# A change to a kernel

A Trainium2 kernel in raw Bass. Each change is traced through the code before it is run; then its result is given, and at the end why.

## The inputs

From the reference program:

~~~python
D_MODEL = 2048
BATCH = 1
SEQ = 256
DEPTH = 1
S5_WIDTH = D_MODEL // 2
S5_GROUP = 16
S5_GROUPS = S5_WIDTH // S5_GROUP
S5_STATE = 64
S5_DT_MIN = 0.001
S5_DT_MAX = 0.1
DN_HEADS = 8
DN_DK = 128
DN_DV = 128
DN_QK_WIDTH = DN_HEADS * DN_DK
DN_V_WIDTH = DN_HEADS * DN_DV
DN_CONV = 4
DN_CHUNK = 64
DN_DT_MIN = 0.001
DN_DT_MAX = 0.1
FFN_DIM = 5632
FFN_CONV = 3
NORM_EPS = 1e-6
OFF_U = S5_WIDTH
OFF_QKV = OFF_U + 2 * DN_QK_WIDTH + DN_V_WIDTH
OFF_Z = OFF_QKV + DN_V_WIDTH
OFF_BETA = OFF_Z + DN_HEADS
OFF_ALPHA = OFF_BETA + DN_HEADS
OFF_GS = OFF_ALPHA + D_MODEL
N_IN = OFF_GS + D_MODEL
SPLITS = [OFF_U, OFF_QKV, OFF_Z, OFF_BETA, OFF_ALPHA, OFF_GS]
GRID_W = 64
CTX_LEN = 256
D_MIX = D_MODEL
D_ATTN = D_MIX // 2
D_RWKV = D_MIX - D_ATTN
HEAD_DIM = 64
N_HEADS_A = D_ATTN // HEAD_DIM
N_KV_HEADS = 4
GQA_GROUP = N_HEADS_A // N_KV_HEADS
WINDOW = 128
BLOCK = 128
BAND = BLOCK + 2 * WINDOW
ROPE_BASE = 10000.0
RWKV_HEAD = 64
N_HEADS_R = D_RWKV // RWKV_HEAD
def setup_inputs(seed=0):
    out = dict(first_inputs(seed))
    for name, value in second_inputs(seed + 1).items():
        if name != "x":
            out[name + "_2"] = value
    return out
def setup_inputs(seed=0):
    import zlib
    import numpy as np
    out = dict(_drawn_inputs(seed))
    spreads = {}
    factors = {'mix_norm_w': 4.271,
     's5_log_dt': 38.352,
     's5_a_re': 64.0,
     's5_a_im': 38.128,
     's5_b_re': 52.584,
     's5_b_im': 54.912,
     's5_c_re': 53.32,
     's5_c_im': 53.736,
     'dn_norm_w': 8.0,
     'ffn_norm_w': 3.855,
     'final_norm_w': 2.742,
     'ada_b_2': 2.781,
     'norm1_g_2': 5.249,
     'norm2_g_2': 26.113,
     'attn_sink_2': 8.0,
     'w_up_2': 13.557,
     'k_k_2': 200.0,
     'k_a_2': 5.173,
     'lnx_g_2': 172.43,
     'lnx_b_2': 200.0,
     'w0_2': 3.664}
    for name, (base, spread) in spreads.items():
        noise = np.random.default_rng([zlib.crc32(name.encode()), seed]).standard_normal(out[name].shape)
        drawn = base * np.exp(spread * noise) if base else spread * noise
        out[name] = jnp.asarray(drawn.astype(out[name].dtype))
    for name, factor in factors.items():
        out[name] = (out[name] * factor).astype(out[name].dtype)
    return out
~~~

## The kernel

This version passes the check below. Parts that the changes do not touch are left out, as marked.

~~~python
import concourse.bass as bass
from concourse import mybir
from contextlib import ExitStack
import numpy as np
F32 = mybir.dt.float32
F32R = mybir.dt.float32r
U32 = mybir.dt.uint32
ALU = mybir.AluOpType
ACT = mybir.ActivationFunctionType
AX = mybir.AxisListType
ds = bass.ds
P = 128
T = 256
# ... lines 14 to 33 left out
    def did(self, name):
        assert self.names[self.k % len(self.names)] == name, (self.names[self.k % len(self.names)], name)
        self.k += 1
        return self.sem
    def at(self, i, name):
        return self.sem, i * len(self.names) + (self.names.index(name) + 1)
    def before(self, i, bodies=1):
# ... lines 41 to 44 left out
for _n, _c in PHASES:
# ... lines 46 to 50 left out
TURN0, _t = {}, 0
for _n, _c in PHASES:
# ... lines 53 to 61 left out
for _n, _c in PARAMS:
# ... lines 63 to 65 left out
def program(nc, d):
    ctx = ExitStack()
    with ctx:
        base = (nc.sbuf_base + 63) // 64 * 64
        def sb(name, shape, offset, dt=F32):
            return nc.alloc_sbuf_tensor_at(name, [P] + list(shape), dt, offset=base + int(offset * KB))
        def sem(name):
            return ctx.enter_context(nc.semaphore(name))
        def steps(name, names):
            return Steps(sem(name), names.split())
# ... lines 76 to 80 left out
        ident = sb("ident", [P], 83.5)
# ... lines 82 to 96 left out
        def pcol(name, n=0, width=1):
            return par[:, COL[name] + n:COL[name] + n + width]
# ... lines 99 to 104 left out
        ada_row, ada_row_d, ada_row_t = sb("ada_row", [512], TMP + 6), sb("ada_row_d", [512], H0 + 17.25), sb("ada_row_t", [512], 60)
# ... lines 106 to 159 left out
        po = [ctx.enter_context(nc.psum_tensor(f"po{n}", [P, 512], F32)) for n in range(4)]
        pa = [ctx.enter_context(nc.psum_tensor(f"pa{n}", [P, 512], F32)) for n in range(4)]
# ... lines 162 to 191 left out
        def split_hi(act, rnd, k, width=PW, ring=4):
# ... lines 193 to 197 left out
            act.activation(w_hi[:, k % 4, 0:width], raw[:, k // 2 % ring, (k % 2) * PW:(k % 2) * PW + width],
                           ACT.Copy).then_inc(hi_ready, 1)
# ... lines 200 to 205 left out
        def products(pe, rnd, k, tiles, bank, act_hi, act_lo, first, last, turn=None, split=None):
            if turn is not None:
                pe.wait_ge(free[bank], turn)
# ... lines 209 to 276 left out
        def split_quarter_act(act, q, out_hi, n, shift=None, h=hf):
            act.wait_ge(*nb_v.at(n, HQ[q]))
            if shift is None:
                last = act.activation(out_hi[:, 4 * q:4 * q + 4, :], h[:, 4 * q:4 * q + 4, :], ACT.Copy)
            else:
                for t in range(4 * q, 4 * q + 4):
                    last = act.activation(out_hi[:, t, :], h[:, t, :], ACT.Identity, bias=shift(t))
            last.then_inc(sa.did(f"hi{q}"), 1)
        def split_quarter_dve(dve, m, q, out_lo, out_hi, shift=None, h=hf):
            s = slice(4 * q, 4 * q + 4)
# ... lines 287 to 300 left out
        def split_act(act, m, out_hi, n, shift=None):
            for q in range(4):
                act.wait_ge(*nv.at(n, ("h0", "h1", "h2", "h")[q]))
                if shift is None:
                    act.activation(out_hi[:, 4 * q:4 * q + 4, :], hf[:, 4 * q:4 * q + 4, :], ACT.Copy)\
                       .then_inc(sa.did(f"hi{q}"), 1)
                else:
                    for t in range(4 * q, 4 * q + 4):
                        last = act.activation(out_hi[:, t, :], hf[:, t, :], ACT.Identity, bias=shift(t))
# ... lines 310 to 316 left out
            eng.sem_inc(settled, 1)
        def quarters(bank):
# ... lines 319 to 325 stand in the diff
        ATT_FIRST = 4 * (ADA_S5 + ADA_DN)
        def ada_slot(m):
# ... lines 328 to 331 left out
        ada_used, ada_copied, ada_cols, ada_read = sem("ada_used"), sem("ada_copied"), sem("ada_cols"), sem("ada_read")
# ... lines 333 to 338 left out
        s5cv = steps("s5_coef_dve", "p1 p2 done")
# ... lines 340 to 347 left out
        unv = steps("unit_dve", q_names(["zero one hot s0 s1 eps rec"] + [f"mul{p}" for p in range(8)]))
# ... lines 349 to 352 left out
        dnv = steps("dn_v", q_names(["df kb el qg kg kd em at aqm aq init"]
                                    + [f"ur{c} st{c}" for c in range(NCH)] + ["var"]))
        dnp = steps("dn_p", q_names(["eg be gc kt kk kq vt"] + [f"ks{c} vn{c} o{c} st{c}" for c in range(NCH)] + ["sum"]))
# ... lines 356 to 377 left out
        def ada_chunk(pe, m, bank):
            c = m % 4
            w, landed, times = ada_slot(m)
            pe.wait_ge(landed, times * 16)
            for t in range(4):
                mm = pe.matmul(bank[32 * t:32 * t + 2, :], cve[:, 4 * c + t, :], w[:, t * 512:t * 512 + 512],
                               start=c == 0, stop=c == 3)
            mm.then_inc(ada_used, 1)
        def ada_columns(pe, b, row, out):
            pe.wait_ge(ada_copied, b + 1)
            for s in range(4):
                mm = pe.matmul(out[:, 2 * s:2 * s + 2], row[:, s * P:s * P + P], ada_sel[:], start=True, stop=True)
            mm.then_inc(ada_cols, 1)
        def ada_act(act, b, row, bank):
            act.wait_ge(ada_used, b * 4 + 4)
            if b:
                act.wait_ge(ada_cols, b)
            act.activation(row[:], bank[:], ACT.Copy).then_inc(ada_copied, 1)
        def ada_dve(dve, b, out):
            dve.wait_ge(ada_cols, b + 1)
            m = out[:, 0:8].rearrange("p (n s) -> p n s", s=2)
            last = dve.tensor_tensor(mod[:, 4 * b:4 * b + 4], m[:, :, 0], pcol("ada_b", 4 * b, 4), ALU.add)
            if b < 8:
                last = dve.tensor_tensor(modc[:, 4 * b:4 * b + 4], m[:, :, 1], pcol("ada_b", 4 * b, 4), ALU.add)
            last.then_inc(ada_read, 1)
        def ada_sel_dve(dve, link):
            link(dve.tensor_tensor(ada_sel[:], ident[:, 0:2], ident[:, 32:34], ALU.add))
            link(dve.tensor_tensor(ada_sel[:], ada_sel[:], ident[:, 64:66], ALU.add))
            dve.tensor_tensor(ada_sel[:], ada_sel[:], ident[:, 96:98], ALU.add).then_inc(ada_sel_set, 1)
# ... lines 407 to 436 left out
        def s5_coef_act(act):
            act.activation(s_w[:, 0, :], pcol("log_dt", 0, 32), ACT.Exp).then_inc(s5ca.did("dt"), 1)
            for _ in range(3):
                yield
            act.wait_ge(*s5cv.at(0, "p1"))
            act.activation(s_w[:, 2, :], s_w[:, 1, :], ACT.Exp).then_inc(s5ca.did("mag"), 1)
            act.wait_ge(*s5cv.at(0, "p2"))
            act.activation(s_w[:, 6, :], s_w[:, 3, :], ACT.Sin).then_inc(s5ca.did("sin"), 1)
            act.activation(s_w[:, 7, :], s_w[:, 3, :], ACT.Sin, scale=0.5).then_inc(s5ca.did("half"), 1)
            yield
        def s5_coef_dve(dve, link):
# ... lines 448 to 451 left out
            dve.tensor_tensor(w(1), lr, w(0), ALU.mult).then_inc(s5cv.did("p1"), 1)
# ... lines 453 to 457 left out
            dve.tensor_scalar(w(3), w(3), PI_IN, -PI_IN, ALU.min, ALU.max).then_inc(s5cv.did("p2"), 1)
# ... lines 459 to 484 left out
        for _b in range(ADA_S5):
# ... lines 486 to 501 left out
        def gate_out(act, n):
            act.wait_ge(used, (ROUND0["w_in"] + 10) * 8 + 2 * n + 2)
            act.activation(gates[:, n, :], gate_bank(n), ACT.Copy).then_inc(free[n % 4], 1)
# ... lines 505 to 508 left out
        def s5_act(act):
            def turns(n):
# ... lines 511 to 513 left out
                act.activation(s_fr[:, n % 2, :], s_io[:], ACT.Copy, scale=th, bias=MAGIC).then_inc(s5r.did("f0"), 1)
                act.wait_ge(*s5r.at(n, "f0"))
                act.activation(s_fr[:, n % 2, :], s_fr[:, n % 2, :], ACT.Copy, bias=-MAGIC).then_inc(s5r.did("f1"), 1)
# ... lines 517 to 525 left out
            def trig(n):
# ... lines 527 to 530 left out
                act.activation(s_sin[:, b, 0, :], s_fr[:, b, :], ACT.Sin, scale=2 * PI_IN).then_inc(s5g.did("sp"), 1)
                act.activation(s_sin[:, b, 1, :], s_fr[:, b, :], ACT.Sin, scale=-2 * PI_IN).then_inc(s5g.did("sn"), 1)
                if n:
                    act.wait_ge(*s5g.at(n - 1, "cos"))
                act.activation(s_hs[:], s_fr[:, b, :], ACT.Sin, scale=PI_IN).then_inc(s5g.did("hs"), 1)
                act.wait_ge(*s5g.at(n, "hs"))
                act.activation(s_hs[:], s_hs[:], ACT.Square).then_inc(s5g.did("sq"), 1)
            def cosine(n):
# ... lines 539 to 541 left out
                act.activation(s_cos[:, n % 2, :], s_hs[:], ACT.Copy, scale=-2.0, bias=1.0).then_inc(s5g.did("cos"), 1)
# ... lines 543 to 642 left out
        def s5_pe(pe):
# ... lines 644 to 661 left out
            def columns(b):
                if b >= 2:
                    pe.wait_ge(ada_read, b - 1)
                ada_columns(pe, b, ada_row, ada_out(b))
            gate = pieces(pe, "w_in", 8, 10, h_hi, h_lo, 16, gate_bank, three_banks("w_in", 10))
            for n in range(S5_N):
# ... lines 668 to 674 left out
                for m in ADA_AT[n]:
                    if m % 4 == 0 and m:
                        pe.wait_ge(ada_copied, m // 4)
# ... lines 678 to 726 left out
        def unit_dve(dve):
# ... lines 728 to 731 left out
            dve.tensor_copy(n_hot[S], ident[S, 0:16].unsqueeze(2).broadcast_to([16, 16, P])).then_inc(unv.did("hot"), 1)
            yield
            dve.tensor_reduce(n_s[S], ident[S, 0:8], AX.X, ALU.add).then_inc(unv.did("s0"), 1)
            dve.wait_ge(*unv.at(0, "s0"))
            dve.tensor_scalar(n_s[S], n_s[S], float(P) - 1.0, 1.0, ALU.mult, ALU.add).then_inc(unv.did("s1"), 1)
# ... lines 737 to 741 left out
            dve.wait_ge(*unv.at(0, "s1"))
# ... lines 743 to 757 left out
        def rows_act(act):
# ... lines 759 to 763 left out
            act.activation(d_g[H8, 1, :], d_g[H8, 1, :], ACT.Exp).then_inc(rwa.did("exp"), 1)
            act.wait_ge(*rwa.at(0, "exp"))
            act.activation(d_g[H8, 1, :], d_g[H8, 1, :], ACT.Ln, bias=1.0).then_inc(rwa.did("ln"), 1)
            act.activation(d_ea[H8], pcol("a_log")[H8], ACT.Exp).then_inc(rwa.did("ea"), 1)
# ... lines 768 to 770 left out
            act.activation(d_rows[H8, 1, :], d_rows[H8, 0, :], ACT.Exp).then_inc(rwa.did("egc"), 1)
            act.wait_ge(*rwv.at(0, "kdec"))
            act.activation(d_g[H8, 0, :], d_g[H8, 0, :], ACT.Exp).then_inc(rwa.did("kdec"), 1)
# ... lines 774 to 780 left out
        def rows_dve(dve, link):
            g0, g1 = d_g[H8, 0, :], d_g[H8, 1, :]
# ... lines 783 to 790 left out
            dve.tensor_tensor(g1, g1, g0, ALU.min).then_inc(rwv.did("neg"), 1)
# ... lines 792 to 795 left out
            dve.tensor_scalar(g1, g1, d_ea[H8], -1.0, ALU.mult, ALU.mult).then_inc(rwv.did("g"), 1)
# ... lines 797 to 846 left out
        def invert_dve(dve, n, sets, masks):
            for by_pe, by_dve, (i_a, i_t, i_tt, i_p), b, want in sets:
                dve.tensor_tensor(i_tt, i_a, over(masks[:, 0:1, :], i_p), ALU.mult).then_inc(by_dve, 1)
            for by_pe, by_dve, (i_a, i_t, i_tt, i_p), b, want in sets:
                dve.wait_ge(by_dve, n * 17 + 1)
                dve.tensor_tensor(i_tt, i_tt, over(ident[:].unsqueeze(1), i_p), ALU.add).then_inc(by_dve, 1)
# ... lines 853 to 881 left out
        def narrow(bank, first=0):
# ... lines 883 to 943 left out
        def tok(c):
            return c // 2, slice(C * (c % 2), C * (c % 2) + C)
        DN_TURNS = 27
        DN_SPAN = 4 * DN_TURNS
# ... lines 948 to 958 stand in the diff
            yield
            act.wait_ge(*dnv.at(i, "df"))
            act.activation(d_e1[:], d_e1[:], ACT.Exp).then_inc(dna.did("e1"), 1)
# ... lines 962 to 965 left out
            for a in range(2):
                for t in range(2):
                    m = a * 2 + t
                    last = act.activation(d_bv[:, m, :], pa[3][:, m * P:m * P + P], ACT.Copy,
                                          scale=d_cols[:, t, 1, 2 * i + a:2 * i + a + 1])
# ... lines 971 to 977 left out
            for c in range(NCH):
# ... lines 979 to 981 left out
                act.activation(d_vn[r], pa[1][r, 0:2 * P].rearrange("p (a n) -> p a n", a=2), ACT.Copy)\
# ... lines 983 to 986 left out
            act.wait_ge(*dnp.at(i, f"st{NCH - 1}"))
            b2 = pa[2][:].rearrange("p (a t) -> p a t", a=2)
            act.activation(d_qg[:], b2, ACT.Square).then_inc(dna.did("sq"), 1)
            act.activation(d_o[:], b2, ACT.Copy).then_inc(dna.did("o"), 1)
# ... lines 991 to 1008 left out
        def dn_dve(dve, i):
# ... lines 1010 to 1022 left out
            dve.tensor_tensor(d_kb[:], b2(2), k, ALU.mult).then_inc(dnv.did("kb"), 1)
# ... lines 1024 to 1026 left out
            dve.wait_ge(*dnv.at(i, "kb"))
# ... lines 1028 to 1040 left out
            dve.tensor_tensor(i_a[:], b4(0), i_a[:], ALU.mult).then_inc(dnv.did("at"), 1)
# ... lines 1042 to 1048 left out
            for c in range(NCH):
# ... lines 1050 to 1058 left out
                dve.wait_ge(*dnp.at(i, f"st{c}"))
# ... lines 1060 to 1062 left out
                last.then_inc(dnv.did(f"st{c}"), 1)
# ... lines 1064 to 1067 left out
        def dn_pe(pe, i):
# ... lines 1069 to 1086 left out
            pe.wait_ge(*dnv.at(i, "kb"))
# ... lines 1088 to 1098 left out
            for c in range(NCH):
                t, r = tok(c)
                cols = slice(c * C, c * C + C)
                if c:
                    pe.wait_ge(*dnv.at(i, f"st{c - 1}"))
# ... lines 1104 to 1113 left out
                for a in range(2):
                    o = slice(a * T + c * C, a * T + c * C + C)
# ... lines 1116 to 1120 left out
                mm.then_inc(dnp.did(f"st{c}"), 1)
# ... lines 1122 to 1127 left out
        def dn_glu_act(act):
            for i in range(4):
                dn = dn_act(act, i)
                for t in range(DN_TURNS):
# ... lines 1132 to 1134 left out
                    if t >= 6 and t % 6 == 0:
                        k = t // 3 - 1
                        act.wait_ge(used, glu_round(i) * 8 + k + 1)
# ... lines 1138 to 1146 stand in the diff
                for t in range(DN_TURNS):
                    next(dn)
                    if t < 24 and t % 3 == 2:
                        split_lo(dve, glu_round(i), t // 3 + LOOK, ring=2)
                    if t >= 7 and t % 6 == 1:
# ... lines 1152 to 1154 left out
                        dve.tensor_tensor(gsg[:, 1, :], glu_bank(i * 8 + k - 1), gsg[:, 0, :], ALU.mult)\
                           .then_inc(free[(k - 1) % 4], 1)
                        dve.wait_ge(*freed("glu", i, 8, k - 1))
# ... lines 1158 to 1166 stand in the diff
            glu = pieces(pe, "glu", 4, 0, ys_hi, ys_lo, 8, glu_bank, three_banks("glu", 0))
            for i in range(4):
                dn = dn_pe(pe, i)
                for t in range(DN_TURNS):
                    next(dn)
                    late = 0 if i else 2
                    if i == 0 and t == late:
# ... lines 1174 to 1186 stand in the diff
        T2 = 2 * T
        zkv = sb("zkv", [16, T2], A0 + 32)
        zk, zv = zkv[:, 0:8, :], zkv[:, 8:16, :]
# ... lines 1190 to 1195 left out
        AT = A0 + 78.25
        t_cos = sb("t_cos", [T], AT)
        t_sin = sb("t_sin", [T], AT + 1)
# ... lines 1199 to 1205 stand in the diff
        t_pt = sb("t_pt", [4, 4, P], A0 + 16)
        def pair(name, shape, offset, size):
            return [sb(f"{name}{e}", shape, offset + e * size) for e in range(2)]
# ... lines 1209 to 1214 left out
        j_a = {x: pair(f"j_a_{x}", [4, C], A0 + 16 + 2 * n, 1) for n, x in enumerate("cl")}
        j_inv = {x: pair(f"j_inv_{x}", [4, C], A0 + 20 + 2 * n, 1) for n, x in enumerate("cl")}
# ... lines 1217 to 1228 left out
        k_rst, k_rows, k_gt = (sb(n, [T], R4 + o) for o, n in enumerate(("k_rst", "k_rows", "k_gt")))
# ... lines 1230 to 1241 left out
        xc_in = sem("xc_in")
        att_in, rwk_in = sem("att_in"), sem("rwk_in")
        k_up_in, k_gate_in = sem("k_up_in"), sem("k_gate_in")
# ... lines 1245 to 1253 stand in the diff
            out = []
            for s in range(NCH):
                for n in per_chunk(s, x == "l" and s == NCH - 1, x == "c" and s == 0):
# ... lines 1257 to 1260 left out
        pre_p = {x: steps(f"pre_p_{x}", "s0 s1 a0 a1 vt bk0 bk1 hd0 hd1 im0 im1 nt0 nt1 nv0 nv1 "
                          + lat(x, "bh ab0 ab1 kh ak0 ak1 ") + "sum " + lat(x, "bonus")) for x in "cl"}
        pre_a = {x: steps(f"pre_a_{x}", "vs s0 s1 a0 t0 a1 t1 pk vt gi0 g0 gi1 g1 bk0 bk1 nv0 nv1") for x in "cl"}
# ... lines 1264 to 1281 left out
        X, I, inv_bank = (pa[2], po[2]), (pa[0], po[0], pa[1], po[1]), (pa[3], po[3])
# ... lines 1283 to 1285 left out
        def mix_scales(dve, link, row, scale, g):
            link(dve.scalar_tensor_tensor(nscale[:, row, :], scale, 1.0, pcol(g, 0, KD), ALU.add, ALU.mult))
# ... lines 1288 to 1366 left out
        def under_q_act(act):
            for s in range(32):
                if s + 1 in NORM_AT:
# ... lines 1370 to 1375 left out
                    act.activation(n_sqs[:, j % 2, :], zk[:, j, :], ACT.Square, scale=pcol("k_k", j))\
# ... lines 1377 to 1380 left out
                if s - 1 in VT_AT:
                    j = VT_AT[s - 1]
                    act.wait_ge(vtp, j + 1)
                    act.activation(t_v[:, :, j * P:j * P + P], pa[1][:].rearrange("p (n c) -> p n c", n=4), ACT.Copy)\
                       .then_inc(vta, 1)
                yield
        def under_q_dve(dve):
            for s in range(32):
# ... lines 1389 to 1401 left out
                if s - 1 in ROPE_AT:
# ... lines 1403 to 1407 left out
                    dve.wait_ge(*rov.at(n, "cos"))
                    dve.tensor_tensor(tile, tile, t_rot[:], ALU.add).then_inc(rov.did("add"), 1)
# ... lines 1410 to 1459 stand in the diff
                act.activation(t_pt[:, n], quarters(po[n % 2]), ACT.Copy).then_inc(ata.did(f"t{n}"), 1)
            turned(0)
            turned(1)
# ... lines 1463 to 1488 stand in the diff
            st = t_st[b % 2]
            dve.wait_ge(*aea.at(b, "e"))
            dve.tensor_tensor(st[:, 2, :], st[:, 2, :], st[:, 3, :], ALU.add).then_inc(agv.did("den"), 1)
# ... lines 1492 to 1502 stand in the diff
                if k % 4 == 1 and f == 0:
                    act.wait_ge(*freed(phase, i, 4, k // 2))
                    act.activation(conv_a[:], conv_a[:], ACT.Silu).then_inc(ff_silu, 1)
                if k % 4 == 1 and f == 1:
                    act.wait_ge(used, rnd * 8 + k + 1)
                    act.wait_ge(ff_prod, j + KF)
                    act.activation(conv_a[:], po[k // 2][:, 0:T], ACT.Silu).then_inc(free[k // 2], 1)
                if k % 4 == 3:
                    act.wait_ge(ff_prod, j + (KF * f + 1))
                    settle(act)
                    act.activation(f_hi[:, ds(j, 1), :], conv_v[:], ACT.Copy).then_inc(ff_hi, 1)
            round_act(act, phase, 22, body)
        def ffn_up_dve(dve, phase, f, round_dve, conv):
            def body(i, rnd, k):
# ... lines 1517 to 1522 left out
                if k % 4 == 3:
# ... lines 1524 to 1530 left out
                    else:
                        dve.wait_ge(*freed(phase, i, 4, o - 1))
                        dve.tensor_tensor(conv_v[:], po[o][:, 0:T], conv_a[:], ALU.mult).then_inc(free[o], 1)
# ... lines 1534 to 1613 left out
        def two(bank, first=0):
# ... lines 1615 to 1617 left out
        def prep_pe(pe, j, x, q):
            A, V, Q = pre_a[x], pre_v[x], pre_p[x]
# ... lines 1620 to 1718 left out
        def prep_act(act, j, x, q):
            A, V, Q = pre_a[x], pre_v[x], pre_p[x]
# ... lines 1721 to 1724 left out
            for n, (out, col) in enumerate(((k_s, "w0"), (k_a, "a0"))):
                for e in range(2):
                    act.wait_ge(*Q.at(j, f"a{e}"))
                    settle(act)
                    act.activation(out[e][:], I[e][:, n * T:n * T + T], ACT.Sigmoid,
                                   bias=par[:, ds(j + (COL[col] + 8 * e), 1)]).then_inc(A.did(f"{'sa'[n]}{e}"), 1)
                    if n:
                        act.wait_ge(*A.at(j, f"a{e}"))
                        settle(act)
                        act.activation(k_kd[e][:], k_a[e][:], ACT.Identity, bias=k_oka[:, ds(j, 1)],
                                       scale=par[:, ds(j + COL["k_a"], 1)]).then_inc(A.did(f"t{e}"), 1)
# ... lines 1736 to 1738 left out
            act.activation(k_vt[:, B], two(I[2]), ACT.Copy).then_inc(A.did("vt"), 1)
            for e in range(2):
                act.wait_ge(*V.at(j, f"cs{e}"))
                act.activation(k_gi[e][:], k_cs[e][:], ACT.Exp, scale=DECAY).then_inc(A.did(f"gi{e}"), 1)
                act.activation(k_g[e][:, U], k_cs[e][:], ACT.Exp, scale=-DECAY).then_inc(A.did(f"g{e}"), 1)
# ... lines 1744 to 1751 left out
            for e in range(2):
                act.wait_ge(*Q.at(j, f"nv{e}"))
                act.activation(k_nv[e][:, U], two(I[2 + e]), ACT.Copy).then_inc(A.did(f"nv{e}"), 1)
            yield
            yield
        def prep_pool(pool, j, x, q):
            A, G = pre_a[x], pre_g[x]
# ... lines 1759 to 1779 left out
        def prep_dve(dve, j, x, q):
            A, V, Q = pre_a[x], pre_v[x], pre_p[x]
# ... lines 1782 to 1784 left out
            def scale(name, e=0):
# ... lines 1786 to 1819 left out
            dve.wait_ge(*A.at(j, "g1"))
# ... lines 1821 to 1866 left out
        def chunk_pe(pe, j, x, q):
            A, V, Q = ch_a[x], ch_v[x], ch_p[x]
# ... lines 1869 to 1921 left out
        def chunk_act(act, j, x, q):
            for s in range(NCH):
# ... lines 1924 to 1934 left out
                for e in range(2):
                    r = half(order(e)[s] % 2)
                    act.wait_ge(*ch_p[x].at(j, f"u{e}_{s}"))
                    act.activation(k_u[e][r], X[e][r, P:2 * P], ACT.Copy).then_inc(ch_a[x].did(f"u{e}_{s}"), 1)
                yield
                yield
        def chunk_dve(dve, j, x, q):
            V, Q = ch_v[x], ch_p[x]
            U = slot(x, q)
            for s in range(NCH):
# ... lines 1945 to 1955 left out
                for e in range(2):
# ... lines 1957 to 1962 left out
                    if zero:
                        dve.tensor_scalar(k_S[e][:], X[e][:, 0:P], g, None, ALU.mult).then_inc(V.did(f"sa{e}_{s}"), 1)
# ... lines 1965 to 1983 left out
        def post_act(act, j, q):
            act.wait_ge(*ch_p["l"].at(j, f"d0_{NCH - 1}"))
            act.activation(k_y[:], X[0][:, T:T2], ACT.Copy).then_inc(po_a.did("y0"), 1)
            yield
            act.wait_ge(*po_p.at(j, "gate"))
            act.activation(k_gt[:], I[2][:, 0:T], ACT.Copy).then_inc(po_a.did("gt"), 1)
# ... lines 1990 to 1997 left out
        def post_dve(dve, j, q):
# ... lines 1999 to 2001 left out
            def scale(name):
# ... lines 2003 to 2005 left out
            dve.tensor_tensor(k_y[:], X[1][:, T:T2], k_y[:], ALU.add).then_inc(po_v.did("y1"), 1)
# ... lines 2007 to 2027 left out
        def first_keys_dve(dve):
            dve.wait_ge(rows_rec, 1)
            dve.tensor_copy(k_rows[0:32], n_rows[0:32]).then_inc(home, 1)
            dve.tensor_scalar(k_oka[:], pcol("k_a", 0, 8), -1.0, 1.0, ALU.mult, ALU.add).then_inc(home, 1)
            dve.wait_ge(ada_read, 24)
            for e in range(2):
                dve.memset(X[e][:, 0:P], 0.0).then_inc(home, 1)
# ... lines 2035 to 2046 left out
        def load_ada_att(sp):
# ... lines 2048 to 2051 left out
            sp.wait_ge(*ata.before(8))
            sp.wait_ge(*atp.before(8))
# ... lines 2054 to 2091 left out
        def down_and_norms_dve(dve, link):
# ... lines 2093 to 2098 left out
            for i in range(4):
                for q in range(24):
                    rnd = i * 3 + (ROUND0["ffn_down"] + q // 8)
                    if q % 6 == 5:
# ... lines 2103 to 2105 left out
                        dve.tensor_tensor(x[:, n, :], po[o][:, 0:T], x[:, n, :], ALU.add).then_inc(free[o], 1)
# ... lines 2107 to 2143 left out
            for t in range(KD):
                ins = dve.scalar_tensor_tensor(x[:, t, :], x[:, t, :], pcol("final_norm", t), rstd_c, ALU.mult, ALU.mult)
# ... lines 2146 to 2155 left out
        def block2_pool(pool):
# ... lines 2157 to 2159 left out
            for t, n in ((t_cos, "t_cos"), (t_sin, "t_sin"), (t_perm, "t_perm"), (t_band, "t_band")):
                pool.dma_start(t[:], d[n]).then_inc(att_in, 16)
            pool.wait_ge(*ata.before(8))
            pool.wait_ge(*atp.before(8))
# ... lines 2164 to 2166 left out
        def block2_act(act, round_act):
            def on_kv(i, rnd, k):
                if k % 2:
                    act.wait_ge(used, rnd * 8 + k + 1)
                    settle(act)
                    act.activation(kv[:, ds(k // 2, 1), :], po[k // 2][:], ACT.Copy).then_inc(free[k // 2], 1)
# ... lines 2173 to 2177 left out
            for r in range(6, 10):
                for k in range(8):
                    rnd = r + ROUND0["w_in2"]
                    split_hi(act, rnd, k + LOOK)
                    if r < 8 and k % 2:
                        act.wait_ge(used, rnd * 8 + k + 1)
                        act.activation(q[:, (r - 6) * 4 + k // 2, :], po[k // 2][:, 0:T], ACT.Copy).then_inc(free[k // 2], 1)
                    next(under)
# ... lines 2186 to 2191 stand in the diff
            norm_pick(act, 0).then_inc(home, 1)
            act.wait_ge(home, 5)
            rk_act(act)
            act.wait_ge(*po_v.before(8))
            for n, src in enumerate((q, zr)):
                for m in range(2):
                    s = slice(8 * n + 4 * m, 8 * n + 4 * m + 4)
                    act.activation(o_hi[:, s, :], src[:, 4 * m:4 * m + 4, :], ACT.Copy).then_inc(sa.did(f"hi{2 * n + m}"), 1)
# ... lines 2200 to 2206 left out
        def block2_dve(dve, round_dve, conv):
# ... lines 2208 to 2212 left out
            link(dve.tensor_tensor(ts0[:], pcol("ts_prev", 0, 28), pcol("ts_next", 0, 28), ALU.add))
            link(dve.tensor_scalar(ts0[:], ts0[:], -1.0, 1.0, ALU.mult, ALU.add))
            def shift_round(dst, n0, base_n, at0, wide=True):
                def body(i, rnd, k):
                    if k % 2:
# ... lines 2218 to 2221 left out
                        shifted(dve, out, po[o][:, 0:w], ds(i * 4 + (base_n + o), 1), wide,
                                i * 8 + (at0 + 2 * o), free[o])
                return body
            def low_round(i, rnd, k):
                if k % 2:
# ... lines 2227 to 2230 left out
                    shifted(dve, out, po[o][:, 0:T2 if o < 2 else T], slice(n, n + 1), o < 2, i * 8 + (32 + 2 * o), free[o])
# ... lines 2232 to 2237 left out
            for r in range(6, 10):
                for k in range(8):
                    rnd = r + ROUND0["w_in2"]
                    if r >= 8 and k % 2:
                        o, n = k // 2, (r - 8) * 4 + k // 2
                        dve.wait_ge(used, rnd * 8 + k + 1)
                        shifted(dve, zr[:, n, :], po[o][:, 0:T], slice(18 + n, 19 + n), False, 40 + 2 * n, free[o])
                    next(under)
# ... lines 2246 to 2260 stand in the diff
            for n, src in enumerate((q, zr)):
                for m in range(2):
                    s = slice(8 * n + 4 * m, 8 * n + 4 * m + 4)
# ... lines 2264 to 2266 left out
            def on_out(i, rnd, k):
                if k % 2:
# ... lines 2269 to 2271 left out
                    dve.scalar_tensor_tensor(xt, po[o][:, 0:T], mod[:, ds(i * 4 + (32 + o), 1)], xt,
# ... lines 2273 to 2285 left out
            for n in range(4):
                scaled_dve(dve, n, lambda t: pcol("final2", t), x, rstd[:])
        def block2_pe(pe):
# ... lines 2289 to 2291 left out
            pe.wait_ge(*rov.before(10))
            pe.wait_ge(vta, 2)
            att_scores_pe(pe, 0)
# ... lines 2295 to 2304 stand in the diff
            pe.wait_ge(*k0v.at(0, "zero"))
            pe.matmul(pa[1][:, 0:T], k_pick[0:32], k_rows[0:32], start=True, stop=True).then_inc(k0p.did("norm"), 1)
            pe.wait_ge(*k0v.at(0, "kk"))
# ... lines 2308 to 2319 left out
        def load_phase(sp, phase, name, rounds, first=False, between=None, after=None):
            if first:
                load_round(sp, chunk_rows(name), 0, 0, first=True)
            elif between is not None:
# ... lines 2324 to 2326 left out
            elif after is not None:
                load_round(sp, chunk_rows(name), ROUND0[phase], 0, chunks=(0, 1), ring=after)
                sp.wait_ge(ada_used, 4 * (ADA_S5 + ADA_DN))
# ... lines 2330 to 2332 left out
        def load_gates_and_ada(sp):
            w_in = chunk_rows("w_in")
            for n in range(S5_N + 2):
# ... lines 2336 to 2340 left out
                    sp.wait_ge(lo_ready, (ROUND0["w_in"] + 10) * 8)
                if n >= 2:
                    for m in ADA_AT[n - 2]:
# ... lines 2344 to 2350 stand in the diff
                if what == "glu":
                    load_round(sp, chunk_rows("glu"), ROUND0["glu"] + n // 4, n // 4 * 4, chunks=(n % 4,), ring=2)
                else:
# ... lines 2354 to 2365 left out
        def _(sp):
# ... lines 2367 to 2371 left out
            sp.dma_start(ident[:], d["ident"]).then_inc(par_in, 16)
# ... lines 2373 to 2389 left out
        def _(act):
# ... lines 2391 to 2411 left out
            for r in range(2):
                for k in range(8):
                    split_hi(act, r, k + LOOK)
                    if k % 2:
                        act.wait_ge(used, r * 8 + k + 1)
                        act.activation(u[:, r * 4 + k // 2, :], evacuate(k // 2), ACT.Copy).then_inc(free[k // 2], 1)
# ... lines 2418 to 2438 left out
            for h in range(2):
                act.activation(ys_hi[:, 4 * h:4 * h + 4, :], u[:, 4 * h:4 * h + 4, :], ACT.Copy).then_inc(branch_done, 1)
# ... lines 2441 to 2443 left out
            act.activation(yd_hi[:], z[:], ACT.Copy).then_inc(branch_done, 1)
            def on_merge(i, rnd, k):
# ... lines 2446 to 2448 left out
                act.activation(m_hi[:, o, :], gates[:, o, :], ACT.Copy).then_inc(mrg_a, 1)
# ... lines 2450 to 2458 left out
        def _(dve):
# ... lines 2460 to 2532 left out
            dve.tensor_copy(d_hot[H8], ident[H8, 0:8].unsqueeze(2).broadcast_to([HEADS, 8, P])).then_inc(dn_wide, 1)
            dve.wait_ge(mask_in, 16)
            dve.wait_ge(gate_done, 8)
            dve.memset(po[3][:], 0.0).then_inc(ada_zero, 1)
# ... lines 2537 to 2553 left out
            def on_out(i, rnd, k):
                if k % 2:
# ... lines 2556 to 2558 left out
                    dve.tensor_tensor(xt, po[o][:, 0:T], xt, ALU.add).then_inc(free[o], 1)
# ... lines 2560 to 2568 left out
        def _(pe):
# ... lines 2570 to 2595 left out
            pe.wait_ge(ada_read, ADA_S5)
# ... lines 2597 to 2600 left out
            pe.wait_ge(ada_read, ADA_S5 + ADA_DN)
# ... lines 2602 to 2636 left out
    before = same & (t[:, None] < t[None, :])
# ... lines 2638 to 2769 left out
~~~

## The check

Each version is built for the chip and then run in the instruction-level simulator with its race detector on. The run must end, and the outputs must be finite and agree with the reference within bounds. A version can fail by a data race, a semaphore race, a deadlock, NaN or inf, wrong values, a read of memory that it has not written, or a refusal by the build. The simulator fills memory that was never written with NaN and refuses most reads of bytes that still belong to an earlier tile.

## Change 1, to the kernel above

~~~diff
--- before.py
+++ after.py
@@ -319,7 +319,7 @@
             return bank[:].rearrange("p (m s) -> p m s", m=4)
         def b4(n):
             return quarters(pa[n])
-        ADA_S5, ADA_DN, ADA_ATT = 10, 6, 8
+        ADA_S5, ADA_DN, ADA_ATT = 10, 10, 4
         ada_landed = [sem("ada_landed0"), sem("ada_landed1")]
         att_landed = [sem(f"ada_att_landed{n}") for n in range(3)]
         ada_third = sb("ada_third", [2 * PW], A0 + 24)
@@ -948,11 +948,10 @@
         DN_ADA = {}
         for _b in range(ADA_DN):
             _t = _b * DN_SPAN // ADA_DN
-            for _c in range(4):
-                DN_ADA[_t + 3 * _c] = ("chunk", 4 * (ADA_S5 + _b) + _c)
-            DN_ADA[_t + 10] = ("row", ADA_S5 + _b)
-            DN_ADA[_t + 12] = ("columns", ADA_S5 + _b)
-            DN_ADA[_t + 14] = ("read", ADA_S5 + _b)
+            for _c, _at in enumerate((0, 2, 4, 5)):
+                DN_ADA.setdefault(_t + _at, []).append(("chunk", 4 * (ADA_S5 + _b) + _c))
+            for _what, _at in (("row", 6), ("columns", 8), ("read", 9)):
+                DN_ADA.setdefault(_t + _at, []).append((_what, ADA_S5 + _b))
         def dn_in(i):
             return (qkv[:, 2 * i + o:2 * i + o + 2, :] for o in (0, 8, 16))
         def dn_act(act, i):
@@ -1138,9 +1137,9 @@
                         if i or k > 1:
                             act.wait_ge(*glu_v.before(i * 4 + k // 2))
                         act.activation(gsg[:, 0, :], glu_bank(i * 8 + k), ACT.Sigmoid).then_inc(free[k % 4], 1)
-                    what, b = DN_ADA.get(i * DN_TURNS + t, (None, 0))
-                    if what == "row":
-                        ada_act(act, b, ada_row_d, po[3])
+                    for what, b in DN_ADA.get(i * DN_TURNS + t, ()):
+                        if what == "row":
+                            ada_act(act, b, ada_row_d, po[3])
         def dn_glu_dve(dve):
             for i in range(4):
                 dn = dn_dve(dve, i)
@@ -1158,9 +1157,9 @@
                         dve.tensor_tensor(gates[:, n, :], gates[:, n, :], gsg[:, 1, :], ALU.mult)\
                            .then_inc(glu_v.did("out"), 1)
                         dve.wait_ge(*glu_v.at(n, "out"))
-                    what, b = DN_ADA.get(i * DN_TURNS + t, (None, 0))
-                    if what == "read":
-                        ada_dve(dve, b, po[3])
+                    for what, b in DN_ADA.get(i * DN_TURNS + t, ()):
+                        if what == "read":
+                            ada_dve(dve, b, po[3])
             for _ in dn_tail_dve(dve, 3):
                 pass
         def dn_glu_pe(pe):
@@ -1174,13 +1173,13 @@
                         pe.wait_ge(branch_lo, 2)
                     if late <= t < 24 + late:
                         next(glu)
-                    what, b = DN_ADA.get(i * DN_TURNS + t, (None, 0))
-                    if what == "chunk":
-                        if b % 4 == 0:
-                            pe.wait_ge(ada_read, b // 4)
-                        ada_chunk(pe, b, po[3])
-                    if what == "columns":
-                        ada_columns(pe, b, ada_row_d, po[3])
+                    for what, b in DN_ADA.get(i * DN_TURNS + t, ()):
+                        if what == "columns":
+                            ada_columns(pe, b, ada_row_d, po[3])
+                        if what == "chunk":
+                            if b % 4 == 0:
+                                pe.wait_ge(ada_read, b // 4)
+                            ada_chunk(pe, b, po[3])
         xc = sb("xc", [KD, T], H0)
         acc_c = sb("acc_c", [2 * T], H0 + 16)
         rstd_c = par[:, COL["ffn_conv"]:COL["ffn_conv"] + T]
@@ -1199,7 +1198,7 @@
         t_perm = sb("t_perm", [P], AT + 2)
         t_rot = sb("t_rot", [T], AT + 2.5)
         t_band = sb("t_band", [2, T2], AT + 3.5)
-        t_dg = sb("t_dg", [4, P], AT + 7.5)
+        t_o = [sb(f"t_o{e}", [T], AT + 7.5 + e) for e in range(2)]
         t_st = [sb(f"t_st{e}", [4, 4], AT + 9.5 + e / 16) for e in range(2)]
         t_v = sb("t_v", [4, T], H0 + 16)
         t_s = [sb(f"t_s{e}", [4, T2], A0 + 8 * e) for e in range(2)]
@@ -1245,9 +1244,10 @@
         rop = steps("rope_pe", "rot")
         rov = steps("rope_dve", "sin cos add")
         vtp, vta = sem("att_v_pe"), sem("att_v_act")
-        asp, asv = steps("att_s_pe", "s0 s1 s2 s3"), steps("att_s_dve", "s0 s1 s2 s3 m0 m1 m2 m3 c n d")
-        aea, agv = steps("att_e_act", "p0 p1 p2 p3 e"), steps("att_g_dve", "den r g0 g1 g2 g3")
-        atp, ata = steps("att_t_pe", "t0 t1 t2 t3 o"), steps("att_t_act", "t0 t1 t2 t3 o")
+        asp, asv = steps("att_s_pe", "s0 s2 s1 s3"), steps("att_s_dve", "s0 s2 s1 s3 n d")
+        aea, agv = steps("att_e_act", "p0 p1 p2 p3 e"), steps("att_g_dve", "den r o")
+        atp, ata = steps("att_t_pe", "t0 t1 t2 t3 o"), steps("att_t_act", "t0 t1 t2 t3")
+        otp, ota = steps("att_o_pe", "o"), steps("att_o_act", "q")
         low_a = sem("low_act")
         PERIOD = ("O C V C P O V C V O P C O V C O V P C V C O P V O C P O V C P V C P V C P V C P").split()
         def by_chunk(first, per_chunk, x):
@@ -1410,50 +1410,68 @@
                     dve.wait_ge(*rov.at(n, "add"))
                 yield
         ADA0 = ADA_S5 + ADA_DN
+        def att_rows(n):
+            return slice(64 * (n // 2), 64 * (n // 2) + 64), n % 2 * P
         def att_scores_pe(pe, b):
-            for n in range(4):
-                r, q0 = slice(64 * (n // 2), 64 * (n // 2) + 64), n % 2 * P
+            for n in (0, 2, 1, 3):
+                r, q0 = att_rows(n)
                 if b:
                     pe.wait_ge(*asv.at(b - 1, f"s{n}"))
                 pe.matmul(pa[n][:], q[r, b, q0:q0 + P], kv[r, b // 4, :], start=True, stop=True)\
                   .then_inc(asp.did(f"s{n}"), 1)
         def att_columns_pe(pe, b):
-            pe.wait_ge(*ata.at(b, "o"))
-            ada_columns(pe, ADA0 + b, ada_row_t, po[2])
+            ada_columns(pe, b, ada_row_t, po[3])
+        def att_chunk_pe(pe, b, c):
+            ada_chunk(pe, (ADA0 + b // 2) * 4 + b % 2 * 2 + c, po[3])
+        def att_turn_pe(pe, b):
+            pe.wait_ge(*agv.at(b, "o"))
+            if b:
+                pe.wait_ge(*ota.at(b - 1, "q"))
+            for h in range(2):
+                mm = pe.transpose(po[2][:, T + h * P:T + h * P + P], t_o[b % 2][:, h * P:h * P + P], ident[:])
+            mm.then_inc(otp.did("o"), 1)
         def att_pe(pe, b):
+            if b % 2 == 0 and b:
+                att_columns_pe(pe, ADA0 + b // 2 - 1)
             for n in range(4):
-                if b and n == 0:
-                    pe.wait_ge(ada_copied, ADA0 + b)
-                ada_chunk(pe, (ADA0 + b) * 4 + n, po[3])
-                pe.wait_ge(*agv.at(b, f"g{n}"))
+                pe.wait_ge(*aea.at(b, f"p{n}"))
                 if n >= 2:
                     pe.wait_ge(*ata.at(b, f"t{n - 2}"))
                 elif b:
                     pe.wait_ge(*ata.at(b - 1, f"t{n + 2}"))
                 for kb in range(4):
-                    mm = pe.matmul(po[n % 2][:, kb * P:kb * P + P], t_s[b % 2][:, n, kb * P:kb * P + P], t_dg[:, n, :],
-                                   start=True, stop=True)
+                    mm = pe.transpose(po[n % 2][:, kb * P:kb * P + P], t_s[b % 2][:, n, kb * P:kb * P + P], ident[:])
                 mm.then_inc(atp.did(f"t{n}"), 1)
-            if b:
-                pe.wait_ge(ada_read, ADA0 + b)
+                if n == 1 and b:
+                    att_turn_pe(pe, b - 1)
+                if n == 3:
+                    if b % 2 == 0 and b:
+                        pe.wait_ge(ada_read, ADA0 + b // 2)
+                    att_chunk_pe(pe, b, 0)
             for n in range(4):
-                r, q0 = slice(64 * (n // 2), 64 * (n // 2) + 64), n % 2 * P
+                a, h = n // 2, n % 2
                 pe.wait_ge(*ata.at(b, f"t{n}"))
-                vcol = slice((2 * (b // 4) + n // 2) * 64, (2 * (b // 4) + n // 2) * 64 + 64)
+                if n == 0 and b:
+                    pe.wait_ge(*agv.at(b - 1, "o"))
+                vcol = slice((2 * (b // 4) + a) * 64, (2 * (b // 4) + a) * 64 + 64)
                 for kb in range(4):
-                    mm = pe.matmul(po[2][r, q0:q0 + P], t_v[:, kb, vcol], t_pt[:, n, kb, :],
+                    mm = pe.matmul(po[2][:, (2 * h + a) * 64:(2 * h + a) * 64 + 64], t_pt[:, n, kb, :], t_v[:, kb, vcol],
                                    start=kb == 0, stop=kb == 3)
             mm.then_inc(atp.did("o"), 1)
+            att_chunk_pe(pe, b, 1)
         def att_exp_act(act, b, heads):
             st = t_st[b % 2]
             for n in heads:
                 if n == 0:
                     act.wait_ge(*asv.at(b, "n"))
-                act.activation(t_s[b % 2][:, n, :], t_s[b % 2][:, n, :], ACT.Exp, bias=st[:, 1, n:n + 1], scale=0.125,
+                act.activation(t_s[b % 2][:, n, :], t_s[b % 2][:, n, :], ACT.Exp, bias=st[:, 1, n:n + 1],
                                accum_out=st[:, 2, n:n + 1]).then_inc(aea.did(f"p{n}"), 1)
                 if n == 3:
                     act.wait_ge(*asv.at(b, "d"))
                     act.activation(st[:, 3, :], st[:, 3, :], ACT.Exp).then_inc(aea.did("e"), 1)
+        def att_query_act(act, b):
+            act.wait_ge(*otp.at(b, "o"))
+            act.activation(q[:, b, :], po[2][:, T:2 * T], ACT.Copy).then_inc(ota.did("q"), 1)
         def att_act(act, b):
             def turned(n):
                 act.wait_ge(*atp.at(b, f"t{n}"))
@@ -1463,26 +1481,24 @@
             if b < 7:
                 att_exp_act(act, b + 1, (0, 1))
             turned(2)
+            turned(3)
+            if b:
+                att_query_act(act, b - 1)
             if b < 7:
                 att_exp_act(act, b + 1, (2, 3))
-            turned(3)
-            ada_act(act, ADA0 + b, ada_row_t, po[3])
-            act.wait_ge(*atp.at(b, "o"))
-            act.activation(q[:, b, :], po[2][:, 0:T], ACT.Copy).then_inc(ata.did("o"), 1)
+            if b % 2:
+                ada_act(act, ADA0 + b // 2, ada_row_t, po[3])
         def att_scores_dve(dve, b):
             sink = pcol("sink", 2 * b, 2).unsqueeze(2).broadcast_to([P, 2, 2])
             st = [t_st[b % 2][:, k, :].rearrange("p (a n) -> p a n", a=2) for k in range(4)]
             if b > 1:
                 dve.wait_ge(*atp.at(b - 2, "t3"))
-            for n in range(4):
+            for n in (0, 2, 1, 3):
                 dve.wait_ge(*asp.at(b, f"s{n}"))
-                dve.tensor_tensor(t_s[b % 2][:, n, :], pa[n][:], t_band[:, n % 2, :], ALU.add).then_inc(asv.did(f"s{n}"), 1)
-            for n in range(4):
-                dve.wait_ge(*asv.at(b, f"s{n}"))
-                dve.tensor_reduce(t_st[b % 2][:, 0, n:n + 1], t_s[b % 2][:, n, :], AX.X, ALU.max).then_inc(asv.did(f"m{n}"), 1)
-            dve.wait_ge(*asv.at(b, "m3"))
-            dve.scalar_tensor_tensor(st[0], st[0], 0.125, sink, ALU.mult, ALU.max).then_inc(asv.did("c"), 1)
-            dve.wait_ge(*asv.at(b, "c"))
+                dve.tensor_tensor_reduce(t_s[b % 2][:, n, :], pa[n][:], t_band[:, n % 2, :], 0.125,
+                                         pcol("sink", 2 * b + n // 2), ALU.add, ALU.max,
+                                         t_st[b % 2][:, 0, n:n + 1]).then_inc(asv.did(f"s{n}"), 1)
+            dve.wait_ge(*asv.at(b, "s3"))
             dve.tensor_scalar(st[1], st[0], -1.0, None, ALU.mult).then_inc(asv.did("n"), 1)
             dve.tensor_tensor(st[3], sink, st[0], ALU.subtract).then_inc(asv.did("d"), 1)
         def att_scale_dve(dve, b):
@@ -1492,11 +1508,12 @@
             dve.wait_ge(*agv.at(b, "den"))
             dve.reciprocal(st[:, 2, :], st[:, 2, :]).then_inc(agv.did("r"), 1)
             dve.wait_ge(*agv.at(b, "r"))
-            for n in range(4):
-                if b:
-                    dve.wait_ge(*atp.at(b - 1, f"t{n}"))
-                dve.tensor_scalar(t_dg[:, n, :], ident[:], st[:, 2, n:n + 1], None, ALU.mult)\
-                   .then_inc(agv.did(f"g{n}"), 1)
+            dve.wait_ge(*atp.at(b, "o"))
+            if b >= 2:
+                dve.wait_ge(*otp.at(b - 2, "o"))
+            share = st[:, 2, :].rearrange("p (a h) -> p h a", a=2).unsqueeze(3).broadcast_to([P, 2, 2, 64])
+            four = lambda v: v.rearrange("p (h a c) -> p h a c", h=2, a=2)
+            dve.tensor_tensor(four(t_o[b % 2][:]), four(po[2][:, 0:T]), share, ALU.mult).then_inc(agv.did("o"), 1)
         def ffn_up_act(act, phase, f, round_act):
             def body(i, rnd, k):
                 j = i * 2 + k // 4
@@ -2186,6 +2203,7 @@
             att_exp_act(act, 0, range(4))
             for b in range(8):
                 att_act(act, b)
+            att_query_act(act, 7)
             act.activation(zl[:, 0, :], zl[:, 0, :], ACT.Tanh).then_inc(low_a, 1)
             act.activation(zg[:, 0, :], zg[:, 0, :], ACT.Sigmoid).then_inc(low_a, 1)
             act.activation(zg[:, 1, :], zg[:, 1, :], ACT.Sigmoid).then_inc(low_a, 1)
@@ -2246,15 +2264,13 @@
                     split_lo(dve, rnd, k + LOOK)
             all_freed(dve, "w_out2")
             att_scores_dve(dve, 0)
-            att_scale_dve(dve, 0)
             for b in range(8):
                 if b < 7:
                     att_scores_dve(dve, b + 1)
-                if b:
-                    ada_dve(dve, ADA0 + b - 1, po[2])
-                if b < 7:
-                    att_scale_dve(dve, b + 1)
-            ada_dve(dve, ADA0 + 7, po[2])
+                if b % 2 == 0 and b:
+                    ada_dve(dve, ADA0 + b // 2 - 1, po[3])
+                att_scale_dve(dve, b)
+            ada_dve(dve, ADA0 + 3, po[3])
             dve.wait_ge(rwk_in, 48)
             first_keys_dve(dve)
             rk_dve(dve)
@@ -2295,10 +2311,9 @@
             for b in range(8):
                 if b < 7:
                     att_scores_pe(pe, b + 1)
-                if b:
-                    att_columns_pe(pe, b - 1)
                 att_pe(pe, b)
-            att_columns_pe(pe, 7)
+            att_turn_pe(pe, 7)
+            att_columns_pe(pe, ADA0 + 3)
             pe.wait_ge(low_a, 3)
             pe.wait_ge(ada_read, 24)
             pe.wait_ge(rwk_in, 48)
@@ -2344,7 +2359,7 @@
                         ada_load(sp, m)
         def load_glu_and_ada(sp):
             first = 4 * ADA_S5
-            at = {b: t for t, (what, b) in DN_ADA.items() if what == "chunk"}
+            at = {b: t for t, actions in DN_ADA.items() for what, b in actions if what == "chunk"}
             turn = {("glu", n): DN_TURNS * (n // 4) + 6 * (n % 4) - (19 if n % 4 < 2 else 16) for n in range(16)}
             turn.update({("ada", m): at[m - 2] + 0.5 if m >= first + 2 else -12.5 for m in at})
             for what, n in sorted(turn, key=turn.get):
~~~

### Trace

1. Hunks in order.
- `ADA_S5, ADA_DN, ADA_ATT` goes from 10, 6, 8 to 10, 10, 4.
- `DN_ADA` becomes lists, with offsets 0, 2, 4, 5, then 6, 8, 9. Its ACT, DVE, PE and SP readers follow.
- `t_dg` (2 KiB at AT+7.5) becomes two `t_o` of 1 KiB.
- The `asp/asv/agv/ata` names change, and `otp`, `ota` are new.
- PE: scores go in order 0, 2, 1, 3, ada columns move to `po[3]`, plain transposes replace the diagonal product, the output goes token-major into `po[2][:, 0:T]`, and a turn goes into `po[2][:, T:2T]`.
- ACT: `scale` is dropped from Exp, `att_query_act` is added, and `ada_act` runs on odd b.
- DVE: `tensor_tensor_reduce` is added, and `att_scale_dve` now divides the output.
- The drivers of the three engines change.

2. Does the ada total hold? 10+10+4 = 24, the `ada_read` value waited for later. Attention chunks are `(ADA0 + b // 2) * 4 + b % 2 * 2 + c`: b=0 gives 80, 81; b=1 gives 82, 83; b=7 gives 94, 95. They are contiguous from `ATT_FIRST` = 80, and `c == 0` starts the group at even b. The body of `load_ada_att` is left out.

3. Does the DN schedule fit? `_t` is 0, 10, 21, 32, 43, 54, 64, 75, 86, 97. The last read is at 106 < 108. The closest pair is read at 9 and next chunk at 10, where PE waits `ada_read`. `ada_copied` is met by ACT at +6 before PE columns at +8. The wait edges point to earlier turns; the generators' inner waits are partly left out. The dict comprehension for `at` unpacks each list and keeps one entry per chunk.

4. Scores. PE issues s0, s2, s1, s3, and DVE consumes and increments in the same order, so `at` gives b*6+1, +2, +3, +4. Before scores(b), `atp(b-2, t3)` protects `t_s[b%2]`. The new instruction has one PSUM input, `pa[n]`, with `t_band` in SBUF and a [P,1] sink. Its result is max(0.125*(s+band), sink), and the stored scores are already scaled, so dropping `scale=0.125` from Exp matches. Sink index `2 * b + n // 2` equals the old broadcast, indexed by a. The `s3` wait closes the read of `st[0]`.

5. Layout. For n = 2a+h the output is at column (2h+a)*64, tokens on partitions. `share` is "p (a h) -> p h a" with c broadcast: three free dims, matching "(h a c)". Transposing columns h*P..h*P+P puts (a, c) on partitions and tokens at T+h*P. Copied into `q[:, b, :]`, that is the old layout. Dividing after the product is algebraically the same.

6. Is there a cycle? At b=2:
- PE columns(ADA0) wait for ACT `ada_act` of b=1, which needs chunk 83 from `att_pe(1)`.
- PE at n=1 waits `agv(1,"o")`, which needs `atp(1,"o")`, and `ota(0,"q")`, done in `att_act(1)`.
- PE at n=3 waits `ada_read` ADA0+1; DVE issues that `ada_dve` before `att_scale_dve(2)`, which alone waits for `atp(2,"o")`.
- ACT query(1) waits for the turn at n=1 of b=2, issued before PE's output loop.

At the end, turn(7) waits `ota(6,"q")`, done in `att_act(7)`, and columns(23) wait `ada_copied` 24 from odd b=7. No cycle appears.

7. Is `po[3]` safe? `ada_act` copies it before `ada_copied`, columns wait for that, DVE reads after `ada_cols`, and the next even chunk waits `ada_read`. At b=2 the columns' bits are cleared by the chunk's `start`. Ordered throughout.

8. Is `po[2]` safe? Byte level first. DVE's read of 0:T precedes `agv o`, which the next output loop awaits. ACT's read of T:2T precedes `ota q`, which the next turn awaits. `t_o[b%2]` is rewritten after `otp(b-2)`. Bytes are covered.

9. Bank level on `po[2]`: does anything order ACT's read of T:2T against PE's writes of 0:T? At b=1, ACT does `turned(3)` and then `att_query_act(act, 0)`, which waits only `otp(0,"o")` and reads `po[2][:, T:2 * T]`. PE, after n=3 of the transposes, waits `ata(1,"t0")` and `agv(0,"o")` and writes `po[2]` for n=0, then `t1`, `t2`, `t3` for the rest. The n=3 group starts on exactly the increment after which ACT begins its read. No `ota` wait stands before those matmuls; `ota(b - 1, "q")` stands only in `att_turn_pe`. So a TensorE write and a ScalarE read of one bank, all four quadrants, are unordered. The Trainium skill's PSUM page says such a pair collides even at disjoint columns. The passing code read q out and had PE wait `ata o` before any further write to that bank.

10. Same bank, DVE against ACT. `att_scale_dve(1)` reads `po[2][:, 0:T]` after `atp(1,"o")`, while ACT's query(0) may still read; nothing orders them. At the tail, `first_keys_dve` waits `ada_read` 24 and then does `dve.memset(X[e][:, 0:P], 0.0)` with X[1] = `po[2]`. `ada_read` 24 derives from columns after turn(7), not from `ota(7,"q")`, so ACT's last read of that bank is unordered with the memset. The old chain passed through `ata o`.

11. Loads after attention wait `ata.before(8)` and `atp.before(8)`. These now end at t3 and at the output matmul, before `agv(7,"o")` writes `t_o[1]` and reads `t_st[1]`, and before turn(7) reads `t_o[1]`. Formerly `t_dg` and `t_st` were finished by `atp o`. Whether those loads land at AT+7.5..9.6 is in left-out lines, so this stays possible.

12. Weighing. Arithmetic, layout, counts and progress close. What remains is ordering: step 9 on every b from 1 to 7, step 10 beside it, step 11 possible. All have the same form, and step 9 is met first. The doubt is whether the detector judges by bank or by bytes, since the bytes themselves are ordered. The forecast is a PSUM bank conflict on `po[2]`.

Verdict before the run: it fails with a data race (chance of passing: 42 in 100).

### Result

The version failed with a data race.

~~~text
PsumBankConflict: PSUM bank conflict (core 0): Activation READ(po2) and the earlier PE WRITE(po2) both use PSUM bank 2, partitions 0-31, and nothing orders them: the earlier instruction is PE instruction #14778 and engine Activation is only synchronized with PE instructions through #14767.
Prior Instruction I-20255 :  PE Matmult out=[dt.float32@po2_set+128:[[512, 128], [1, 64]]] in=[dt.float32@t_v_148_set+512:[[1024, 128], [1, 64]], dt.float32@t_pt_151_set+768:[[2048, 128], [1, 128]]] start_tensor_calc=False stop_tensor_calc=False tile_size=(128, 128) tile_position=(0, 0) 
Current Instruction I-3981 : ACT Activation wait:S[att_o_pe]>=1 out=[dt.float32@q_137_set:[[2048, 128], [1, 256]]] in=[dt.float32@po2_set+256:[[512, 128], [1, 256]], 0, 1, 0] func=ActivationFunctionType.Copy  update:S[att_o_act]++1
~~~

## Trying a fix

Step 9: Activation's `po2+256` read is `att_query_act`; PE #14778 writes `po2+128`, while ACT knows PE only through #14767. The output loop must await `ota`. Step 10's memset needs that edge before the final columns; step 11's loads likely need it instead of `ata`.

~~~diff
--- before.py
+++ after.py
@@ -1454,4 +1454,5 @@
                 if n == 0 and b:
                     pe.wait_ge(*agv.at(b - 1, "o"))
+                    pe.wait_ge(*ota.at(b - 1, "q"))
                 vcol = slice((2 * (b // 4) + a) * 64, (2 * (b // 4) + a) * 64 + 64)
                 for kb in range(4):
@@ -2067,5 +2068,5 @@
             for m in range(4 * (ADA_S5 + ADA_DN), 96):
                 ada_load(sp, m)
-            sp.wait_ge(*ata.before(8))
+            sp.wait_ge(*ota.before(8))
             sp.wait_ge(*atp.before(8))
             rk_loads(sp)
@@ -2177,5 +2178,5 @@
             for t, n in ((t_cos, "t_cos"), (t_sin, "t_sin"), (t_perm, "t_perm"), (t_band, "t_band")):
                 pool.dma_start(t[:], d[n]).then_inc(att_in, 16)
-            pool.wait_ge(*ata.before(8))
+            pool.wait_ge(*ota.before(8))
             pool.wait_ge(*atp.before(8))
             for t, n in ((k_masks, "k_masks"), (k_bd, "k_bd"), (k_rst, "k_rst")):
@@ -2314,4 +2315,5 @@
                 att_pe(pe, b)
             att_turn_pe(pe, 7)
+            pe.wait_ge(*ota.at(7, "q"))
             att_columns_pe(pe, ADA0 + 3)
             pe.wait_ge(low_a, 3)
~~~

Query(b-1) now ends before any output matmul of b, and so before `att_scale_dve(b)`. Its turn was issued at n=1, so no cycle arises. Query(7) now precedes the last columns, hence `ada_read` 24 and the memset. Both loaders wait for the last query, which follows the last turn and division. The remaining risk is a fault in left-out loads or in values after attention, which the first stop hid. Chance of passing: 82 in 100.

The patched version passed the check.

The run confirms that the version passes with the waits together; none was tested alone, and the patched version was not run on a chip. The new `ota` waits cure the conflict but give up the overlap of ACT's turn read with the output matmuls. "The output loop must await `ota`" is too strong: a turn in another bank with its own waits would also do. The loader waits rest on a guess at left-out lines, and no run showed that they were needed. Nor was it shown that the memset needs the `ota` wait before the final columns: DVE also waits for `rwk_in` 48 before `first_keys_dve`, and the loads now held behind `ota` may already give that order, but the lines that increment `rwk_in` are left out.

## Why change 1 failed

By the Trainium skill's PSUM page, two engines on one bank and quadrant need an order even where their columns are disjoint, so a chip is exposed whenever this write and read overlap (not run). Before the change, ACT's query copy incremented `ata o`, and `att_columns_pe` waited for it before PE wrote `po[2]` again, so one wait covered both the bytes and the bank.

The trace in hindsight. The forecast was right, and step 9 decided it: it named the bank, both engines and the missing wait at b = 1. Step 12's doubt is settled: the detector judges a PSUM pair of two engines by bank and quadrant, not by bytes alone. Step 10's DVE pair and tail memset were real gaps on the printed lines, though the run stopped before it reported them; the patched version orders both through PE. Step 11 stays open: the patched version moves its loads behind `ota`, but where they land rests on left-out lines. Steps 2 and 3 also leaned partly on left-out bodies.

To carry over. When a change puts a second tile into another column range of a PSUM bank already in use, list every engine that touches the bank and find an order, direct or through another engine, for each cross-engine pair of accesses that share a 32-partition quadrant of it; waits that order only the bytes are not enough.
